# A change to a kernel

A Trainium2 kernel in Tile. Each change is traced through the code before it is run; then its result is given, and at the end why.

## The inputs

From the reference program:

~~~python
D_MODEL = 1024
BATCH = 1
SEQ = 1024
DEPTH = 1
DEC_BATCH = 8
DEC_SEQ = 8
PAST_LEN = 4096
PAGE_SIZE = 128
POOL_WINDOWS = (2, 4, 8, 16)
N_POOL_GROUPS = len(POOL_WINDOWS)
POOL_WIDTH = D_MODEL // 2
POOL_GROUP_DIM = POOL_WIDTH // N_POOL_GROUPS
POOL_STATE = max(POOL_WINDOWS) - 1
ATTN_PATTERNS = ((128, 1), (512, 4), (2048, 16))
N_ATTN_GROUPS = len(ATTN_PATTERNS)
HEAD_DIM = 64
HEADS_PER_GROUP = 4
N_HEADS = N_ATTN_GROUPS * HEADS_PER_GROUP
QKV_WIDTH = N_HEADS * HEAD_DIM
ATTN_OUT_WIDTH = HEADS_PER_GROUP * HEAD_DIM
GATE_WIDTH = D_MODEL
IN_SPLITS = (POOL_WIDTH, POOL_WIDTH + QKV_WIDTH, POOL_WIDTH + 2 * QKV_WIDTH,
             POOL_WIDTH + 3 * QKV_WIDTH, POOL_WIDTH + 3 * QKV_WIDTH + GATE_WIDTH)
IN_WIDTH = POOL_WIDTH + 3 * QKV_WIDTH + 2 * GATE_WIDTH
D_FF = 4 * D_MODEL
QBLOCK = 128
EPS = 1e-6
F32 = jnp.float32
kernel_name = 'gated_pool_dilated_attn_decoder_step'
_drawn_inputs = setup_inputs
def setup_inputs(seed: int = 0) -> dict:
    key = jax.random.key(seed)
    ks = jax.random.split(key, 20)
    nrm = lambda k, shape, sc: jax.random.normal(k, shape, F32) * sc
    return {
        'x_prompt': nrm(ks[0], (BATCH, SEQ, D_MODEL), 1.0),
        'x_sample': nrm(ks[1], (DEC_BATCH, DEC_SEQ, D_MODEL), 1.0),
        'state_pool': nrm(ks[2], (DEPTH, DEC_BATCH, POOL_STATE, POOL_WIDTH), 1.0),
        'cache_kv1': nrm(ks[3], (DEPTH, DEC_BATCH, min(ATTN_PATTERNS[0][0], PAST_LEN), 2, HEADS_PER_GROUP, HEAD_DIM), 1.0),
        'cache_kv2': nrm(ks[4], (DEPTH, DEC_BATCH, min(ATTN_PATTERNS[1][0], PAST_LEN), 2, HEADS_PER_GROUP, HEAD_DIM), 1.0),
        'cache_kv3': nrm(ks[5], (DEPTH, DEC_BATCH, min(ATTN_PATTERNS[2][0], PAST_LEN), 2, HEADS_PER_GROUP, HEAD_DIM), 1.0),
        'ln1': 1.0 + nrm(ks[6], (DEPTH, D_MODEL), 0.02),
        'w_in': nrm(ks[7], (DEPTH, D_MODEL, IN_WIDTH), D_MODEL ** -0.5),
        'q_norm': 1.0 + nrm(ks[8], (DEPTH, N_HEADS, HEAD_DIM), 0.02),
        'k_norm': 1.0 + nrm(ks[9], (DEPTH, N_HEADS, HEAD_DIM), 0.02),
        'pool_lin': nrm(ks[10], (DEPTH, N_POOL_GROUPS, POOL_GROUP_DIM, POOL_GROUP_DIM), POOL_GROUP_DIM ** -0.5),
        'pool_scale': 1.0 + nrm(ks[11], (DEPTH, POOL_WIDTH), 0.02),
        'w_pa': nrm(ks[12], (DEPTH, POOL_WIDTH, D_MODEL), POOL_WIDTH ** -0.5),
        'w_pb': nrm(ks[13], (DEPTH, ATTN_OUT_WIDTH, D_MODEL), ATTN_OUT_WIDTH ** -0.5),
        'w_o': nrm(ks[14], (DEPTH, D_MODEL, D_MODEL), D_MODEL ** -0.5),
        'ln2': 1.0 + nrm(ks[15], (DEPTH, D_MODEL), 0.02),
        'w_up': nrm(ks[16], (DEPTH, D_MODEL, D_FF), D_MODEL ** -0.5),
        'w_down': nrm(ks[17], (DEPTH, D_FF, D_MODEL), D_FF ** -0.5),
    }
def setup_inputs(seed=0):
    import zlib
    import numpy as np
    out = dict(_drawn_inputs(seed))
    spreads = {}
    factors = {'ln1': 2.726, 'q_norm': 8.0, 'k_norm': 3.852, 'pool_scale': 5.874, 'ln2': 9.881}
    for name, (base, spread) in spreads.items():
        noise = np.random.default_rng([zlib.crc32(name.encode()), seed]).standard_normal(out[name].shape)
        drawn = base * np.exp(spread * noise) if base else spread * noise
        out[name] = __import__('jax').numpy.asarray(drawn.astype(out[name].dtype))
    for name, factor in factors.items():
        out[name] = (out[name] * factor).astype(out[name].dtype)
    return out
~~~

## The kernel

This version passes the check below. Parts that the changes do not touch are left out, as marked.

~~~python
from contextlib import ExitStack
import concourse.bass as bass
import concourse.tile as tile
from concourse import mybir
from concourse._compat import with_exitstack
F32 = mybir.dt.float32
F32R = mybir.dt.float32r
AF = mybir.ActivationFunctionType
ALU = mybir.AluOpType
AX = mybir.AxisListType
PSUM = bass.MemoryType.PSUM
DRAM = bass.MemoryType.DRAM
P = 128
D = 1024
SEQ = 1024
NB, NT = 8, 8
TOK = SEQ + NB * NT
KD = D // P
CH = 384
CHUNKS = ((0, 384), (384, 384), (768, 320))
EPS = 1e-6
NEG = -1.0e30
WIN = (128, 512, 2048)
DIL = (1, 4, 16)
HD = 64
KPC = 4
# ... lines 27 to 33 stand in the diff
    v_, s_, g_, t_ = nc.vector, nc.scalar, nc.gpsimd, nc.tensor
    dma = nc.sync.dma_start
    dma_st = nc.sync.dma_start
    def pool(name, bufs=1, **kw):
        return ctx.enter_context(tc.tile_pool(name=name, bufs=bufs, **kw))
    turn = {}
    def rr(p, shape, dt, name, tag, bufs):
        n = turn[p, tag] = turn.get((p, tag), -1) + 1
        return p.tile(shape, dt, name=name, tag=f"{tag}.{n % bufs}", bufs=1)
    cp = pool("const")
# ... lines 44 to 64 left out
    actp = acts.enter_context(tc.tile_pool(name="act", bufs=1, side="right"))
    act_t = [actp.tile([P, KD, TOK], F32R, name=f"act{hl}") for hl in range(2)]
    act = [[t[:, k, :] for k in range(KD)] for t in act_t]
    act4 = [[t[:, k, :].rearrange("p (r l) -> p r l", r=4) for k in range(KD)] for t in act_t]
    R4 = TOK // 4
    def part4(c):
        return slice(CHUNKS[c][0] // 4, (CHUNKS[c][0] + CHUNKS[c][1]) // 4)
    def pieces(c):
        c0, n = CHUNKS[c]
        for q in range(4):
            a, b = max(c0, q * R4), min(c0 + n, (q + 1) * R4)
            if a < b:
                yield slice(a - c0, b - c0), slice(a, b), slice(4 * (a - q * R4) + q, 4 * (b - 1 - q * R4) + q + 1, 4)
# ... lines 78 to 85 left out
    def split(dst_hi, dst_lo, src):
        ins = s_.activation(dst_hi, src, AF.Copy)
        v_.tensor_tensor(dst_lo, src, dst_hi.bitcast(F32), op=ALU.subtract)
        return ins
    def fetch(src, name, a):
        raw = rr(wp, [P, 512], F32, name=f"raw_{name}_{a}", tag="raw", bufs=3)
        dma(raw, src[:, a:a + 512])
        return raw
    coming_up = []
    def ask_ahead():
        for p in coming_up[:3]:
            if p["raw"] is None:
                p["raw"] = fetch(p["src"], p["name"], p["a"])
    def line_up(src, name, *after):
        wt = places[:, place[0] % 3]
        place[0] += 1
        for a, key in zip(range(0, src.shape[1], 512), after):
            coming_up.append(dict(src=src, name=name, a=a, key=key, wt=wt, raw=None))
        ask_ahead()
        return wt
    def feed():
        while coming_up and coming_up[0]["key"] in ends_of:
            p = coming_up.pop(0)
            cs = slice(p["a"], p["a"] + 512)
            ins = split(p["wt"][:, 0, cs], p["wt"][:, 1, cs], p["raw"])
            behind_pe(ins, ends_of[p["key"]])
            if p["a"] + 512 == p["src"].shape[1]:
                throttle.append(ins)
            ask_ahead()
    def panel(src, name, between=None, after=None):
        n = src.shape[1]
        wt = places[:, place[0] % 3]
        place[0] += 1
        for a in range(0, n, 512):
            raw = fetch(src, name, a)
            if between is not None:
                between(a // 512)
            ins = split(wt[:, 0, a:a + 512], wt[:, 1, a:a + 512], raw)
            if after is not None:
                behind_pe(ins, after[a // 512])
        throttle.append(ins)
        return wt
    def by_k(wt, kb=KD):
# ... lines 129 to 134 left out
    def gemm(out, n_k, lhs, rhs, by_k=False, middle=None):
# ... lines 136 to 139 left out
        for j, (a, b, k) in enumerate(terms):
            last_mm[0] = t_.matmul(out, lhs(a, k), rhs(b, k), start=(j == 0), stop=(j == len(terms) - 1))
            if middle and j == len(terms) // 2 - 1:
                middle()
    dp = pool("dram", space=DRAM)
    o_d = [None] + [dp.tile([P, 4, 2, R4 - 16], F32, name=f"o_d{g}") for g in (1, 2)]
    st_d = [None] + [dp.tile([SEQ, 8], F32, name=f"st_d{g}") for g in (1, 2)]
    amix_d = dp.tile([P, 4, 4, R4], F32, name="amix_d")
    attn_d = dp.tile([P, 2, 4, R4], F32, name="attn_d")
    mix_d = [dp.tile([P, 2, 6, CH], F32, name=f"mix_d{c}") for c in range(3)]
    r_d = dp.tile([TOK], F32, name="r_d")
# ... lines 151 to 156 stand in the diff
    acc_p = accs.enter_context(tc.tile_pool(name="acc", bufs=1, space=PSUM))
    spare, held = [0], [0]
    def bank(name):
        held[0] = (held[0] + 1) % 4
        return acc_p.tile([P, 512], F32, name=name, tag=f"acc.{held[0]}", bufs=1)
    def short(name):
        spare[0] = (spare[0] + 1) % 4
        if spare[0] == 4:
            return acc_p.tile([P, 512], F32, name=name, tag="acc.3", bufs=1)
# ... lines 166 to 170 left out
    def spread(dg, r, c, out):
        n = CHUNKS[c][1]
        v_.tensor_tensor(dg, ident.unsqueeze(1).to_broadcast([P, 3, P]),
                         r[:, 3 * c:3 * c + 3].unsqueeze(2).to_broadcast([P, 3, P]), op=ALU.mult)
        t_.matmul(out[:, :n], ones, dg.rearrange("p b t -> p (b t)")[:, :n], start=True, stop=True)
    ctx.enter_context(tc.manual_schedule(engines={mybir.EngineType.PE}))
    pb, pb2, psm, psm2 = ExitStack(), ExitStack(), ExitStack(), ExitStack()
    pa, px, pam = ExitStack(), ExitStack(), ExitStack()
    xp = pa.enter_context(tc.tile_pool(name="pooling", bufs=1, side="right", reuse_waits="tile"))
    ap0 = pb.enter_context(tc.tile_pool(name="att0", bufs=1, reuse_waits="tile"))
    xq = px.enter_context(tc.tile_pool(name="xp", bufs=1, reuse_waits="tile"))
# ... lines 182 to 185 left out
    ps = px.enter_context(tc.tile_pool(name="ps_a", bufs=1, space=PSUM))
    rb_s = xp.tile([P, TOK], F32, name="rb_s")
    smp_t = ap0.tile([P, KD, 2 * NS], F32R, name="smp_t", tag="smp")
    def sample_rows():
        for s in range(2):
            for k in range(KD):
                behind_pe(v_.tensor_copy(smp_t[:, k, s * NS:(s + 1) * NS].rearrange("p (l r) -> p l r", r=4),
                                         act4[s][k][:, :, SEQ // 4:].bitcast(F32).rearrange("p r l -> p l r")))
    xs = {}
    def load_x(c, j):
        c0, n = CHUNKS[c]
        x = rr(xq, [P, 2, CH], F32, name=f"xs{c}_{j}", tag="xs", bufs=12)
        if c + j == 0:
            dma(x[:, 0, :n], i["xT"][:, 0, c0:c0 + n])
            dma(cols, i["cols"])
        else:
            dma(x[:, :, :n], i["xT"][:, 2 * j:2 * j + 2, c0:c0 + n])
        xs[c, "t", j] = x[:, :, :n]
        for k in range(2):
            xs[c, 2 * j + k] = x[:, k, :n]
    def square_x(c):
        t = [xs[c, "t", j] for j in range(4)]
        for j in (3, 0, 1, 2):
            behind_pe(s_.activation(t[j], t[j], AF.Square))
        for j in range(3):
            g_.tensor_tensor(t[3], t[3], t[j], op=ALU.add)
    def split_x(c, k):
        c0, n = CHUNKS[c]
        hi, lo = (act4[s][k][:, :, part4(c)] for s in range(2))
        x = xs[c, k].rearrange("p (l r) -> p r l", r=4)
        s_.activation(hi, x, AF.Copy, scale=ln1[:, k:k + 1])
        v_.scalar_tensor_tensor(lo, x, ln1[:, k:k + 1], hi.bitcast(F32), op0=ALU.mult, op1=ALU.subtract)
    def first(j):
        if j:
            load_x(0, j)
        else:
            dma(xs[0, 1], i["xT"][:, 1, :CH])
# ... lines 223 to 227 left out
    def pool_input(ja, wt, c, middle=None):
        c0, n = CHUNKS[c]
        pts = [acc_tile(f"a{2 * ja + m}_{c}") for m in range(2)]
        for k in range(0, KD, 2):
            for p, (a, b) in enumerate(PASSES):
                for m in range(2):
                    for kk in (k, k + 1):
                        last_mm[0] = t_.matmul(
                            pts[m][:, :n], wt[:, a, kk, m * P:(m + 1) * P], act4[b][kk][:, :, part4(c)],
                            start=(p == 0 and kk == 0), stop=(p == 2 and kk == KD - 1))
# ... lines 238 to 240 left out
    def pool_evac(ja, c, pts):
        c0, n = CHUNKS[c]
        for m in range(2):
            ext = exts[2 * ja + m]
            npr = min(n, SEQ - c0)
            s_.copy(ext[:, 15 + c0:15 + c0 + npr].rearrange("p (l r) -> p l r", r=4),
                    from4(pts[m][:, :n])[:, :npr // 4])
            if npr < n:
                new = from4(pts[m][:, :n])[:, npr // 4:].rearrange("p (t q) r -> p q r t", q=2)
                for q in range(2):
                    s_.copy(ext[:, L:].rearrange("p (b t) -> p b t", b=NB)[:, 4 * q:4 * q + 4, 15:], new[:, q])
# ... lines 252 to 255 left out
    for _ in range(12):
# ... lines 257 to 259 left out
    def x_sums(c):
        n = CHUNKS[c][1]
        rt = [rr(ps, [P, 1], F32, name=f"rt{c}_{b}", tag="rt", bufs=3) for b in range(3)]
        for b in range(3):
            w = min(P, n - b * P)
            for k in range(2):
                t_.matmul(rt[b][:w], xs[c, 6 + k][:, b * P:b * P + w], ones[:, :1], start=(k == 0), stop=(k == 1))
        for b in range(3):
            w = min(P, n - b * P)
            col = slice(3 * c + b, 3 * c + b + 1)
            v_.tensor_scalar(xms[:w, col], rt[b][:w], 1.0 / D, EPS, op0=ALU.mult, op1=ALU.add)
            g_.tensor_tensor(rtok[0][:w, col], xms[:w, col], mhalf[:w, :1], op=ALU.pow)
            v_.tensor_scalar(xeps[0][:w, col], xms[:w, col], EPS, None, op0=ALU.mult)
    def x_spread(c):
# ... lines 274 to 276 left out
        s_.copy(as4(rb_s)[:, :, part4(c)], bc[:, :n].rearrange("p (l q) -> p q l", q=4))
    def by_residue():
# ... lines 279 to 281 left out
        for g, w in ((2, 16), (1, 32)):
# ... lines 283 to 291 left out
            v_.tensor_tensor(mv, X.to_broadcast([P, 8, w]), run.unsqueeze(1).to_broadcast([P, 8, w]), op=ALU.mult)
            moves.append((g, n, mv, to))
        yield
        for g, n, mv, to in moves:
# ... lines 296 to 300 left out
            g_.tensor_tensor(rtok[g][:, :8], xg, mhalf, op=ALU.pow)
            v_.tensor_scalar(xeps[g][:, :8], xg, EPS, None, op0=ALU.mult)
    v_.memset(rtok[0], 0.0)
    for c in range(3):
# ... lines 305 to 311 left out
        if c < 2:
            for k in range(KD):
# ... lines 314 to 318 left out
    dma(cst, i["consts"])
    v_.tensor_scalar(wqs, wqc, HD ** -0.5, None, op0=ALU.mult)
    dma(states, i["stateT"].rearrange("g p b t -> p g (b t)"))
    kn = win("kn")[:, :P]
    for g in range(3):
        dma(kn[2 * g:2 * g + 2], i["qk_norm"][g, 1].rearrange("(j d) -> j d", j=2))
    open_ext(2)
    open_ext(3)
    for c in range(3):
# ... lines 328 to 331 left out
        if c == 1:
# ... lines 333 to 335 left out
            v_.tensor_tensor(wqk, wqs, wk, op=ALU.mult)
# ... lines 337 to 339 left out
    later = []
    def soon(*fs):
        if fs:
            later.append(lambda: (fs[0](), soon(*fs[1:])))
    def flush():
        while later:
            later.pop(0)()
    soon(lambda: next(moving, None), lambda: x_spread(0), lambda: x_spread(1), lambda: x_spread(2),
         lambda: dma_st(r_d.unsqueeze(0), rb_s[:1]))
    def pooling(g, res):
# ... lines 350 to 353 left out
        behind_pe(s_.copy(smp[:, :, :15], old))
        behind_pe(v_.tensor_tensor(run, run, as4(rb_s)[:, :, :SEQ // 4], op=ALU.mult))
        for q in range(2):
            new = smp[:, 4 * q:4 * q + 4, 15:]
            v_.tensor_tensor(new, new, as4(rb_s)[:, :, SEQ // 4 + q::2], op=ALU.mult)
        cur, w = ext, 1
        for st in range(g + 1):
            yield
            if st == 0:
                behind_pe(s_.copy(ends[:, g], ext[:, SEQ:SEQ + 15]))
                behind_pe(s_.copy(old, smp[:, :, 8:]))
            nxt = win(f"win{g}_{st}")
            lo = 2 * w - 1
            behind_pe(v_.tensor_tensor(nxt[:, lo:], cur[:, lo:], cur[:, lo - w:LS - w], op=ALU.add))
# ... lines 368 to 371 left out
        behind_pe(v_.tensor_tensor(fx[:, :w - 1], ssum[:, :w - 1], icnt[:, :w - 1], op=ALU.mult))
        v_.tensor_tensor(a[:, :w - 1], fx[:, :w - 1], a[:, :w - 1], op=ALU.subtract)
        v_.scalar_tensor_tensor(a[:, w - 1:], ssum[:, w - 1:], 1.0 / w, a[:, w - 1:], op0=ALU.mult, op1=ALU.subtract)
# ... lines 375 to 401 left out
    ap1 = pb.enter_context(tc.tile_pool(name="att1", bufs=1, reuse_waits="tile"))
    ap = pb.enter_context(tc.tile_pool(name="att", bufs=1, reuse_waits="tile"))
    ps = pb.enter_context(tc.tile_pool(name="ps_b", bufs=1, space=PSUM, reuse_waits="tile"))
    amp = pam.enter_context(tc.tile_pool(name="amix", bufs=1, reuse_waits="tile"))
    lin = amp.tile([P, 4, P], F32, name="lin")
    dma(lin, i["lin"])
    active, waiting, cool = [], [], [0]
# ... lines 409 to 419 left out
    def step():
# ... lines 421 to 430 left out
        if waiting and cool[0] <= 0:
            r = waiting.pop(0)
# ... lines 433 to 439 left out
        return qk, rr(ap, [P, 256], F32, name=f"v{name}", tag="v", bufs=4)
# ... lines 441 to 451 left out
        for s, copy in ((1, s_.copy), (0, v_.tensor_copy)):
# ... lines 453 to 457 left out
    def qkv_part(g, wts, blk, name, tiles, js, middle=None):
# ... lines 459 to 463 left out
        js = sorted(js, key=lambda j: wts[j])
        N = 256 * len(js)
        at = places[:, wts[js[0]]:wts[js[-1]] + 1:max(1, wts[js[-1]] - wts[js[0]])]
# ... lines 467 to 483 left out
        if js[0] < 2:
            ms = rr(ap1, [P, 8], F32, name=f"ms{name}_{js[0]}", tag="ms", bufs=4)
            r = rr(ap1, [P, 8], F32, name=f"mr{name}_{js[0]}", tag="mr", bufs=4)
            H = 4 * len(js)
# ... lines 488 to 507 left out
    def transposed(g, src, name, dst, w, n=P):
# ... lines 509 to 514 left out
    def attention(g, b, keys, qT, name):
# ... lines 516 to 520 left out
        for hp in range(2):
            for j, (kT, _) in enumerate(keys):
                for e in range(2):
                    rows = slice(e * HD, (e + 1) * HD)
# ... lines 525 to 575 left out
        v_.tensor_tensor(e, over(mm), nm, op=ALU.subtract)
        s_.activation(e, e, AF.Exp)
        v_.tensor_tensor(w, e, den, op=ALU.mult)
        v_.tensor_reduce(mm, w.rearrange("p b g h -> p b h g"), axis=AX.X, op=ALU.add)
        v_.reciprocal(mm, mm)
        v_.tensor_tensor(w, e, over(mm), op=ALU.mult)
# ... lines 582 to 587 left out
        v_.tensor_tensor(oc[0], oc[0], oc[1], op=ALU.add)
        v_.tensor_tensor(oc[0], oc[0], oc[2], op=ALU.add)
# ... lines 590 to 598 left out
        for _ in range(3 if u == 3 else 2):
# ... lines 600 to 618 left out
    kept = {}
# ... lines 620 to 627 left out
        kept[g, b] = (qkT, vt)
        yield
        start(attend_rest(g, b), (g, b))
    def attend_rest(g, b):
# ... lines 632 to 639 left out
        if g:
            if b % 2:
                behind_pe(dma_st(o_d[g][:, b // 2].rearrange("p j l -> p (j l)"), oc))
            if b == 7:
                if g == 2:
                    src, dst = sta[2].rearrange("p r c -> p (r c)"), st_d[2].rearrange("(l r) c -> l (r c)", r=8)
                else:
                    src, dst = sta[1].rearrange("p (x q) c -> p x (q c)", x=2), st_d[1].rearrange("(x l q) c -> l x (q c)", x=2, q=4)
# ... lines 648 to 656 left out
    def piece(kv, j, name):
        t = rr(sp1, [P, KPC, 256], F32, name=f"pc{name}", tag="pc", bufs=2)
        src = i["cache_kv3"]
# ... lines 660 to 664 left out
    def sample_own_keys(qs):
        g = 2
        sc = sp1.tile([P, 65, 4], F32, name="sc", tag="sc")
        js = range(0, 64, KPC)
# ... lines 669 to 685 left out
        v_.tensor_tensor(sc, sc, nm.unsqueeze(1).to_broadcast([P, 65, 4]), op=ALU.add)
# ... lines 687 to 707 left out
    def sample_shared_keys(g, qk, vt):
# ... lines 709 to 731 left out
        def prepare(n):
# ... lines 733 to 740 left out
            for h in range(4):
                rows = slice((h % 2) * HD, (h % 2 + 1) * HD)
# ... lines 743 to 847 left out
        for _ in range(8 if g else 2):
# ... lines 849 to 852 left out
        for _ in range(3):
# ... lines 854 to 873 left out
        v_.tensor_tensor(e, e, mm.unsqueeze(1).to_broadcast([P, 3, 4]), op=ALU.mult)
# ... lines 875 to 891 left out
    def sample_block(g, b, qk, vt):
        rows = o[f"kv{g + 1}_sample"][WIN[g] - NT:].rearrange("t b c -> (t b) c")
        new = new_d.rearrange("t b c -> (t b) c")
        for dst, src in ((rows[:, :256], qk[:64, 256:]), (rows[:, 256:], vt[:64])) + (
                () if g < 2 else ((new[:, :512], qk[:64]), (new[:, 512:], vt[:64]))):
            soon(lambda dst=dst, src=src: behind_pe(dma_st(dst, src)))
        if g < 2:
            start(sample_shared_keys(g, qk, vt), (g, "s"), now=True)
    def prompt_block(g, b, qk, vt):
# ... lines 901 to 908 left out
        if dst is not None:
            kw = rr(ap, [P, 256], F32, name=f"kw{g}_{b}", tag="kw", bufs=1)
            behind_pe(v_.tensor_tensor(kw, qk[:, 256:], wrow, op=ALU.mult))
            soon(lambda: (behind_pe(dma_st(dst[:, :256], kw)), behind_pe(dma_st(dst[:, 256:], vt))))
        start(attend(g, b, qk, vt), (g, "in", b), now=True)
    for g in (2, 1, 0):
        nq = i["qk_norm"]
        if g == 1:
            assert ("p", 3) in done
# ... lines 918 to 920 left out
            ap2 = pb2.enter_context(tc.tile_pool(name="att2", bufs=1, reuse_waits="tile"))
            sp1 = psm.enter_context(tc.tile_pool(name="smp1", bufs=1, side="right", reuse_waits="tile"))
            np_ = psm2.enter_context(tc.tile_pool(name="nat", bufs=1, side="right", reuse_waits="tile"))
            sp = psm2.enter_context(tc.tile_pool(name="smp2", bufs=1, side="right", reuse_waits="tile"))
# ... lines 925 to 930 left out
            v_.tensor_scalar(wT, ident.unsqueeze(1).to_broadcast([P, 2, P]), 0.0, None, op0=ALU.mult)
# ... lines 932 to 935 left out
            for hf in range(2):
                dma(qs[64 * hf:64 * hf + 64], new_d.rearrange("t b c -> (t b) c"))
            wq = sp1.tile([P, 2, 256], F32, name="wq", tag="ss")[:, 0]
            dma(wq, bass.AP(tensor=nq.tensor, offset=nq.offset + 2 * 512, ap=[[0, P], [1, 256]]))
            v_.scalar_tensor_tensor(qs[:, :256], wq, HD ** -0.5, qs[:, :256], op0=ALU.mult, op1=ALU.mult)
# ... lines 941 to 943 left out
        if g == 2:
            dma(wrow, src_w)
# ... lines 946 to 950 left out
        for blks in ((8, 0), (1,), (2,), (3,), (4,), (5,)) + (((6, 7),) if g else ((6,), (7,))):
            if g and 6 in blks:
                next_wts = [(place[0] + j) % 3 for j in range(3)]
                for j, after in enumerate((((7, 0), (6, 1), (6, 1), (7, 1)), ((7, 1), (6, 2), (6, 2), (7, 2)), ((7, 2),) * 4)):
# ... lines 955 to 958 left out
            for js in (((0, 1), (2,)) if blks[0] in (1, 2, 3, 4, 5) else ((0,), (1,), (2,))):
                for b in blks:
                    own = g < 2 and b < 8 and (g, b, js) not in ((1, 7, (1,)), (1, 6, (2,)), (1, 7, (2,)))
# ... lines 962 to 969 left out
                    wide = len(js) == 2
                    qkv_part(g, wts, b, f"{g}_{b}", tiles[b], js, middle if wide else None)
# ... lines 972 to 974 left out
                    if g < 2 and b == 8 and 0 in js:
                        dma(wrow, src_w)
                    if g == 0 and b == 8 and 2 in js:
# ... lines 978 to 982 left out
                    if 2 in js:
                        (sample_block if b == 8 else prompt_block)(g, b, *tiles[b])
                if g == 2 and 2 in js and 8 in blks:
# ... lines 986 to 988 left out
    assert {(0, "s"), (1, "s"), (0, "keys"), (1, "back")} <= done
# ... lines 990 to 993 left out
    gp = pc.enter_context(tc.tile_pool(name="gates", bufs=1, side="right", reuse_waits="tile"))
    rb_g = gp.tile([P, TOK], F32, name="rb_g")
    dma(rb_g, bass.AP(tensor=r_d.tensor, offset=r_d.offset, ap=[[0, P], [1, TOK]]))
    last = []
    units = [(c, m) for c in range(3) for m in range(2)]
    def gate(x, d, c, m, wt, bufs):
        c0, n = CHUNKS[c]
        pg = acc_tile(f"pg{x}{d}_{c}_{m}")
        gemm(pg[:, :n], KD, lambda s, k: wt[:, s, k, m * P:(m + 1) * P], lambda s, k: act[s][k][:, c0:c0 + n],
             middle=step)
        t = rr(gp, [P, CH], F32, name=f"sg{x}{d}_{c}_{m}", tag=f"sg{x}", bufs=bufs)
        v_.tensor_tensor(t[:, :n], pg[:, :n], rb_g[:, c0:c0 + n], op=ALU.mult)
        sigmoids.append(lambda: behind_pe(s_.activation(t[:, :n], t[:, :n], AF.Sigmoid)))
        if ab is not None:
            for f in [sigmoids.pop(0) for _ in range(min(2, len(sigmoids)))]:
                f()
        marks.append(last_mm[0])
# ... lines 1011 to 1015 left out
    def branches():
        nonlocal ab, abp, psc
# ... lines 1018 to 1020 left out
        abp = pc.enter_context(tc.tile_pool(name="ab", bufs=1, reuse_waits="tile"))
        psc = pc.enter_context(tc.tile_pool(name="ps_c", bufs=1, space=PSUM, reuse_waits="tile"))
        ab = abp.tile([P, 2, 6, TOK], F32R, name="ab")
        for c0, n in ((0, 512), (512, 512), (1024, 64)):
            cs = slice(c0, c0 + n)
            for ks in [slice(k, k + 1) for k in range(6)] if n == 512 else [slice(0, 4), slice(4, 6)]:
# ... lines 1027 to 1029 left out
                src = amix_d[:, ks] if ks.start < 4 else attn_d[:, ks.start - 4:ks.stop - 4]
                dma(raw, src.rearrange("p k q l -> p k (q l)")[:, :, cs])
                split(ab[:, 0, ks, cs], ab[:, 1, ks, cs], raw)
    def early(x, d, wt, n):
        ts = []
        for c, m in units[n]:
            ts.append(gate(x, d, c, m, wt, 12 if x == "a" else 3))
            if ab is None and not active and not waiting:
# ... lines 1038 to 1040 left out
    sga0 = early("a", 0, wga, slice(0, 2))
    wga1 = by_k(panel(i["w_in"][12], "ga1", after=marks[1:2] * 4))
    sga0 += early("a", 0, wga, slice(2, 5))
    wgb = by_k(panel(i["w_in"][15], "gb0", after=marks[4:5] * 4))
    sga0 += early("a", 0, wga, slice(5, 6))
    sga1 = early("a", 1, wga1, slice(0, 6))
    sgb0 = early("b", 0, wgb, slice(0, 3))
    while active or waiting:
        step()
    if ab is None:
        branches()
    while sigmoids:
        sigmoids.pop(0)()
    for d in range(4):
# ... lines 1055 to 1061 left out
        for u, (c, m) in enumerate(units):
            c0, n = CHUNKS[c]
            cs = slice(c0, c0 + n)
            ms = slice(m * P, (m + 1) * P)
# ... lines 1066 to 1073 left out
            v_.tensor_tensor(ga[:, :n], pa_[:, :n], ga[:, :n], op=ALU.mult)
            v_.tensor_tensor(gb[:, :n], pb_[:, :n], gb[:, :n], op=ALU.mult)
            v_.tensor_tensor(ga[:, :n], ga[:, :n], gb[:, :n], op=ALU.add)
            if d < 3:
                st = rr(abp, [P, 2, CH], F32R, name=f"mx{name}", tag="mx", bufs=1)
                split(st[:, 0, :n], st[:, 1, :n], ga[:, :n])
                dma_st(mix_d[c][:, :, 2 * d + m, :n], st[:, :, :n].bitcast(F32))
            else:
                last.append((c, m, ga))
                if m == 1:
                    c0 = CHUNKS[c][0]
                    for _, j, t in last:
                        split(*(act[s][6 + j][:, c0:c0 + n] for s in range(2)), t[:, :n])
                    last.clear()
                    for s in range(2):
                        g_.dma_start(act_t[s][:, :6, c0:c0 + n], mix_d[c][:, s, :, :n])
    pc.close()
    accs.close()
    psx = ctx.enter_context(tc.tile_pool(name="ps_x", bufs=1, space=PSUM, reuse_waits="tile"))
    def right(name):
        stack = ExitStack()
        return stack, stack.enter_context(tc.tile_pool(name=name, bufs=1, side="right", reuse_waits="tile"))
    def half(j):
        return slice(j * H, (j + 1) * H)
    def two(t):
        return t.rearrange("p (c n) -> p c n", c=2)
    def by_token(t, j):
        return t.rearrange("p (l q) -> p q l", q=4)[:, 2 * j:2 * j + 2, :]
    def xtile(name):
        return rr(psx, [P, 2, 512], F32, name, "x", 4)
    def xs_of(x):
        return x[:, :, :Q]
    def plane(s, a, j):
        return act_t[s][:, 4 * a:4 * a + 4, half(j)]
    y1s, y1p = right("y1")
# ... lines 1109 to 1115 stand in the diff
    v_.memset(hr, 0.0)
    rbs = {}
    def norm_sums(j):
        rt = xtile(f"rth{j}")[:, 0, :5]
        for b in range(5):
            w = min(P, H - b * P)
            t_.matmul(rt[:w, b:b + 1], sqa[j][:, b * P:b * P + w], ones[:, :1], start=True, stop=True)
        for b, w in ((slice(0, 4), P), (slice(4, 5), H % P)):
            col = slice(5 * j + b.start, 5 * j + b.stop)
            v_.tensor_scalar(hms[:w, col], rt[:w, b], 1.0 / D, EPS, op0=ALU.mult, op1=ALU.add)
            g_.tensor_tensor(hr[:w, col], hms[:w, col], mhalf[:w, b], op=ALU.pow)
    def norm_spread(j):
        dg = np_p.tile([P, 5, P], F32, name=f"dg{j}", tag="dg")
        rbs[j] = xtile(f"bc{j}")
        v_.tensor_tensor(dg, ident.unsqueeze(1).to_broadcast([P, 5, P]),
                         hr[:, 5 * j:5 * j + 5].unsqueeze(2).to_broadcast([P, 5, P]), op=ALU.mult)
        flat = dg.rearrange("p b t -> p (b t)")
        for c in range(2):
            t_.matmul(rbs[j][:, c, :Q], ones, flat[:, c * Q:(c + 1) * Q], start=True, stop=True)
    def normed(k, j):
        v_.scalar_tensor_tensor(two(y[j][k]), two(y[j][k]), ln2[:, k:k + 1], xs_of(rbs[j]), op0=ALU.mult, op1=ALU.mult)
    def first_half(k):
        split(act[0][k][:, half(0)], act[1][k][:, half(0)], y[0][k])
        dma_st(u_d[k], y[0][k])
    todo = []
    place[0] += (2 - (place[0] + 8)) % 3
    for j in range(2):
        for d in range(4):
            wt = by_k(panel(i["w_o"][d], f"o{j}{d}"))
            xr = rr(hq_p, [P, 2, TOK], F32, name=f"xr{j}{d}", tag="xr", bufs=2)
            dma(xr, i["xT"][:, 2 * d:2 * d + 2])
            for m in range(2):
                kk = 2 * d + m
                po = xtile(f"ph{kk}_{j}")
                for c in range(2):
                    cs = slice(j * H + c * Q, j * H + (c + 1) * Q)
                    gemm(po[:, c, :Q], KD, lambda s, k: wt[:, s, k, m * P:(m + 1) * P], lambda s, k: act[s][k][:, cs])
                    if todo:
                        todo.pop(0)()
                v_.tensor_tensor(two(y[j][kk]), xs_of(po), by_token(xr[:, m, :], j), op=ALU.add)
                dma_st(h_d[kk][:, half(j)], y[j][kk])
                if kk == 0:
                    s_.activation(sqa[j], y[j][kk], AF.Square)
                else:
                    sq = rr(hq_p, [P, H], F32, name=f"hq{kk}_{j}", tag="hq", bufs=2)
# ... lines 1161 to 1167 stand in the diff
    y0s.close()
    hqs.close()
# ... lines 1170 to 1176 stand in the diff
    marks_f = []
    spot = [0, 0]
    def raw_tile(name):
        return rr(wq, [P, 2 * (H + 512)], F32, name=f"raw_{name}", tag="raw", bufs=2)
    def sum_tile(name):
        return rr(wp, [P, 512], F32, name=f"sm_{name}", tag="raw", bufs=3)
    def put(t, src, shaped=False):
        view = (lambda a: a.rearrange("p (k n) -> p k n", n=P)) if shaped else (lambda a: a)
        ins = s_.activation(view(t[:, 0]), src, AF.Copy)
        v_.tensor_tensor(view(t[:, 1]), src, view(t[:, 0]).bitcast(F32), op=ALU.subtract)
        marks_f.append(ins)
        return t
    def put_up(src, shaped=False):
        spot[0] += 1
        return put(up_spots[spot[0] % 5], src, shaped)
    def put_down(w, z):
        spot[1] += 1
        at = (8704, 0, 2112, 4224, 6336)[spot[1] % 5]
        return (put(spots[:, at:at + 1024].rearrange("p (s n) -> p s n", s=2), w),
                put(spots[:, at + 1024:at + 2112].rearrange("p (s n) -> p s n", s=2), z))
    def version(hi, lo):
        return lambda s, k, c: (hi, lo)[s][:, k, c * Q:(c + 1) * Q]
    B = {"11": version(plane(0, 0, 0), plane(1, 0, 0)), "21": version(plane(0, 1, 0), plane(1, 1, 0)),
         "22": version(plane(0, 1, 1), plane(1, 1, 1))}
    by4 = lambda n: spots[:, n:n + 4 * H].rearrange("p (k n) -> p k n", k=4)
    sums_at = {1: (plane(0, 0, 1), plane(1, 0, 1)), 2: (by4(0), by4(2176)), 3: (by4(4352), by4(6528))}
# ... lines 1203 to 1236 stand in the diff
        y1s.close()
        up2s, up2 = right("up2")
    def products(x, A, Bv, first):
        for c in range(2):
            terms = [(a, b, k) for a, b in PASSES for k in range(4)]
# ... lines 1242 to 1248 stand in the diff
        load, prep, mm, post = queue[-1]
        queue[-1] = (load, prep, mm, lambda: (post(), f()))
    def run(ahead=3, load_ahead=9):
        n_load = n_prep = 0
        got = {}
        for n in range(len(queue)):
            while n_load < min(len(queue), n + load_ahead):
                if queue[n_load][0]:
                    queue[n_load][0]()
                n_load += 1
            while n_prep < min(len(queue), n + ahead):
                got[n_prep] = queue[n_prep][1]()
# ... lines 1261 to 1266 stand in the diff
    def load_panel(f):
        raws[f] = raw_tile(f"u{f}")
        for a in range(0, 2048, 512):
            dma(raws[f][:, a:a + 512], i["w_up"][f][:, a:a + 512])
    def load_first(f):
        if f % 2 == 0:
            raws["first", f // 2] = raw_tile(f"uf{f}")
        for a in range(2):
            dma(first_quarter(f, a).rearrange("p (k n) -> p k n", k=4),
                i["w_up"][f].rearrange("p (k n) -> p k n", k=8)[:, 4 * a:4 * a + 4, :P])
    def first_quarter(f, a):
# ... lines 1278 to 1286 stand in the diff
        q = {}
        def xt():
            q["x"] = xtile(f"pz{f}")
            return q["x"]
        def weights(m, a):
# ... lines 1292 to 1302 stand in the diff
            firsts[f][1] = t
        def p1():
            step(lambda: weights(0, 0), lambda A: products(xt(), A, B["11"], True), first_post,
# ... lines 1306 to 1314 stand in the diff
                q["x5"] = q["x"]
# ... lines 1316 to 1322 stand in the diff
                v_.tensor_tensor(two(t), two(t), xs_of(q["x"]), op=ALU.add)
                q["u2"] = t
            step(lambda: summed(2, by_tile(sums[1]), quarter(f, 0, 0), ALU.subtract),
                 lambda A: products(xt(), A, B["T2"], True), post)
        def p7():
            def post():
# ... lines 1329 to 1335 stand in the diff
                 lambda A: products(xt(), A, B["T3"], True), post)
        def p3():
            def post():
                z12 = temp(5, f)
                v_.tensor_tensor(two(z12), two(q["u2"]), xs_of(q["x5"]), op=ALU.add)
# ... lines 1341 to 1351 stand in the diff
                 lambda A: products(q["x5"], A, B["22"], False), post)
        def p4():
            def post():
                z21 = q["u2"]
                v_.tensor_tensor(two(z21), two(z21), xs_of(q["x7"]), op=ALU.add)
# ... lines 1357 to 1363 stand in the diff
    groups = [group(f, f < FIRST) for f in range(NG)]
    for f in range(FIRST):
        groups[f][0]()
        if f == 0:
            then(lambda: norm_sums(1))
        groups[f][2]()
        if f == 0:
            then(lambda: (norm_spread(1), make_versions()))
    for f in range(NG):
# ... lines 1373 to 1427 stand in the diff
        def of(f, i_, j_):
            return i["w_down"][f][:, j_ * 1024 + i_ * 512:j_ * 1024 + i_ * 512 + 512]
        def parts(f):
            raw = q[f - f % 2]
# ... lines 1432 to 1441 stand in the diff
            if p == 4:
                dma(kept[1, f], of(f, 1, 1))
            elif p == 1:
                dma(kept[2, f], of(f, 0, 0))
            elif p != 6:
                dma(w, of(f, *((1, 0) if p in (5, 7) else (0, 1))))
            dma(z, z_d[f, :, ZI[p], :])
        def prep(f):
            w, z = parts(f)
            if p in (4, 1):
                w = kept[1 if p == 4 else 2, f]
# ... lines 1453 to 1466 stand in the diff
            if f == 0:
                q["x"] = [xtile(f"pd{p}_{t}") for t in range(4)]
            for t in range(4):
                for c in range(2):
                    for n, (a, b) in enumerate(PASSES):
                        t_.matmul(q["x"][t][:, c, :Q], A[:, a, t * P:(t + 1) * P], Z[:, b, c * Q:(c + 1) * Q],
                                  start=(f == 0 and n == 0), stop=(f == NG - 1 and n == 2))
        for f in range(NG):
            step(lambda f=f: prep(f), lambda AZ, f=f: mm(f, AZ),
# ... lines 1476 to 1480 left out
    for g, n_rows in ((2, 60), (1, 63), (0, 60)):
        src, dst = i[f"cache_kv{g + 1}"], o[f"kv{g + 1}_sample"]
        for w in range(0, WIN[g] - NT, n_rows):
            cut = lambda t, a: t[a:a + n_rows].rearrange("w b c -> w (b c)").rearrange("w (x c) -> (w x) c", x=2)
            shifts.append((cut(dst, w), cut(src, w + NT)))
    late = throttle[13:] + marks_f[:-20]
    for n, (d, a) in enumerate(shifts):
        ins = g_.dma_start(d, a)
        tc.add_manual_dep(ins.ins, late[n * len(late) // len(shifts)].ins.name,
                          mybir.DependencyInfo(mybir.DependencyClass.Sync, mybir.DependencyReason.DATA), reason="pace")
def _constants(np):
    q, k = np.arange(128)[:, None], np.arange(128)[None, :]
    z = lambda ok: np.where(ok, 0.0, NEG)
    parts = [
# ... lines 1495 to 1502 left out
    for r in (1, 4):
        new = j - 128
        ok = np.where(j < 128, j * r + t % r >= t, (new <= t) & ((t - new) % r == 0))
        parts.append(z(ok))
    parts += [
# ... lines 1508 to 1510 left out
    return np.ascontiguousarray(np.concatenate(parts, axis=1).astype(np.float32))
_OUTS = {
    "yT": (1024, 1088), "pool_prompt": (4, 128, 15), "pool_sample": (4, 128, 8, 15),
# ... lines 1514 to 1542 left out
def _outputs(np, r):
    c = np.ascontiguousarray
    y = r["yT"].T
# ... lines 1546 to 1574 left out
~~~

## The check

Each version is built for the chip and then run in the instruction-level simulator with its race detector on. The run must end, and the outputs must be finite and agree with the reference within bounds. A version can fail by a data race, a semaphore race, a deadlock, NaN or inf, wrong values, a read of memory that it has not written, or a refusal by the build. The simulator fills memory that was never written with NaN and refuses most reads of bytes that still belong to an earlier tile. Tile gives a tile its slot at its first write; tiles of one tag take their slots in the order in which the code first writes them, while other ready work may be reordered; a deadlock over slots is found when the kernel is built.

## Change 1, to the kernel above

~~~diff
--- before.py
+++ after.py
@@ -27,7 +27,7 @@
 H = TOK // 2
 Q = TOK // 4
 NG = 16
-FIRST = 3
+FIRST = 5
 @with_exitstack
 def decoder_step(ctx, tc, i, o):
     nc = tc.nc
@@ -151,6 +151,7 @@
     h_d = dp.tile([KD, P, TOK], F32, name="h_d")
     u_d = dp.tile([KD, P, H], F32, name="u_d")
     z_d = dp.tile([NG, P, 7, H], F32, name="z_d")
+    p_d = dp.tile([FIRST, P, H], F32, name="p_d")
     new_d = dp.tile([NT, NB, 768], F32, name="new_d")
     so_d = [dp.tile([NT, NB, 4, 66], F32, name=f"so_d{g}") for g in range(2)]
     accs = ExitStack()
@@ -1109,7 +1110,8 @@
     nps, np_p = right("hn")
     hqs, hq_p = right("hq")
     y0s, y0p = right("y0")
-    y = [[pool_.tile([P, H], F32, name=f"y{j}_{k}") for k in range(KD)] for j, pool_ in enumerate((y0p, y1p))]
+    fours = [[pool_.tile([P, 4, H], F32, name=f"y{j}_{a}") for a in range(2)] for j, pool_ in enumerate((y0p, y1p))]
+    y = [[fours[j][k // 4][:, k % 4] for k in range(KD)] for j in range(2)]
     sqa = [np_p.tile([P, H], F32, name=f"sqa{j}") for j in range(2)]
     hms = np_p.tile([P, 10], F32, name="hms")
     hr = np_p.tile([P, 10], F32, name="hr")
@@ -1161,7 +1163,8 @@
                     s_.activation(sq, y[j][kk], AF.Square)
                     v_.tensor_tensor(sqa[j], sqa[j], sq, op=ALU.add)
         if j == 0:
-            todo += [lambda: norm_sums(0), lambda: norm_spread(0)]
+            wait = lambda: None
+            todo += [wait, wait, lambda: norm_sums(0), wait, lambda: norm_spread(0)]
             todo.append(lambda: [normed(k, 0) for k in range(KD)])
             todo += [lambda k=k: first_half(k) for k in range(KD)]
     assert not todo
@@ -1170,7 +1173,7 @@
     wq = pool("wq", reuse_waits="tile")
     ups = ExitStack()
     up = ups.enter_context(tc.tile_pool(name="up", bufs=1, reuse_waits="tile"))
-    up2s = up2 = op = None
+    up2s = up2 = op = parked = running = None
     spots = places.rearrange("p a s n -> p (a s n)")
     apart = [up.tile([P, 2, 512], F32R, name=f"apart{n}") for n in range(2)]
     up_spots = [spots[:, 8704 + 1024 * n:9728 + 1024 * n].rearrange("p (s n) -> p s n", s=2) for n in range(3)] + apart
@@ -1203,34 +1206,35 @@
     def make_versions():
         nonlocal up2s, up2
         nps.close()
-        fours = ups.enter_context(tc.tile_pool(name="t4", bufs=1, reuse_waits="tile"))
-        sums_at[4] = tuple(fours.tile([P, 4, H], F32R, name=f"t4_{s}") for s in range(2))
+        fours_t = ups.enter_context(tc.tile_pool(name="t4", bufs=1, reuse_waits="tile"))
+        sums_at[4] = tuple(fours_t.tile([P, 4, H], F32R, name=f"t4_{s}") for s in range(2))
         res, rep = right("again")
-        u12, u22 = y[1][:4], y[1][4:]
-        def again(k):
-            t = rr(rep, [P, H], F32, name=f"re{k}", tag="re", bufs=4)
-            dma(t, u_d[k])
-            return t
-        def parts(n, k, f):
-            hi, lo = (t[:, k, :] for t in sums_at[n])
-            split(hi, lo, f)
-        u11 = [again(k) for k in range(4)]
+        u12, u22 = fours[1]
+        u11 = rep.tile([P, 4, H], F32, name="u11")
+        pairs = (slice(0, 2), slice(2, 4))
+        def minus(out, a, b):
+            for k in pairs:
+                v_.tensor_tensor(out[:, k], a[:, k], b[:, k], op=ALU.subtract)
+        def parts(hi, lo, f):
+            for k in pairs:
+                split(hi[:, k], lo[:, k], f[:, k])
+        for k in range(4):
+            dma(u11[:, k], u_d[k])
         for k in range(4):
             normed(k, 1)
-            v_.tensor_tensor(u11[k], u12[k], u11[k], op=ALU.subtract)
-            parts(1, k, u11[k])
+        minus(u11, u12, u11)
+        parts(*sums_at[1], u11)
+        for k in range(4, 8):
+            normed(k, 1)
+        minus(u11, u22, u11)
+        parts(*sums_at[2], u11)
+        minus(u12, u22, u12)
+        parts(*sums_at[3], u12)
+        parts(plane(0, 1, 1), plane(1, 1, 1), u22)
         for k in range(4):
-            normed(4 + k, 1)
-            split(act[0][4 + k][:, half(1)], act[1][4 + k][:, half(1)], u22[k])
-            g_.tensor_tensor(u12[k], u22[k], u12[k], op=ALU.subtract)
-            v_.tensor_tensor(u22[k], u22[k], u11[k], op=ALU.subtract)
-            parts(2, k, u22[k])
-        u21 = [again(4 + k) for k in range(4)]
-        for k in range(4):
-            parts(3, k, u12[k])
-        for k in range(4):
-            g_.tensor_tensor(u21[k], u21[k], u22[k], op=ALU.subtract)
-            parts(4, k, u21[k])
+            dma(u12[:, k], u_d[4 + k])
+        minus(u12, u12, u11)
+        parts(*sums_at[4], u12)
         for n in range(1, 5):
             B[f"T{n}"] = version(*sums_at[n])
         res.close()
@@ -1242,7 +1246,7 @@
             for n, (a, b, k) in enumerate(terms):
                 t_.matmul(x[:, c, :Q], A[:, a, k * P:(k + 1) * P], Bv(b, k, c),
                           start=(first and n == 0), stop=(n == len(terms) - 1), skip_group_check=not first)
-    queue = []
+    queue, later = [], []
     def step(prep, mm, post, load=None):
         queue.append((load, prep, mm, post))
     def then(f):
@@ -1261,6 +1265,8 @@
                 n_prep += 1
             queue[n][2](got.pop(n))
             queue[n][3]()
+            if later:
+                later.pop(0)()
     raws, sums, firsts = {}, {}, {}
     def quarter(f, m, a):
         return raws[f][:, :2048].rearrange("p (k n) -> p k n", k=8)[:, 4 * a:4 * a + 4, m * P:(m + 1) * P]
@@ -1278,9 +1284,12 @@
         n = (f % 2 * 2 + a) * 512
         return raws["first", f // 2][:, n:n + 512]
     def temp(n, name):
-        return rr(up if n < 3 else up2, [P, H], F32, name=f"t{n}_{name}", tag=f"t{n}", bufs=FIRST if n < 3 else 1)
+        return rr(up if n < 3 else up2, [P, H], F32, name=f"t{n}_{name}", tag=f"t{n}", bufs=2 if n < 3 else 1)
+    def park(n, name):
+        return rr(up, [P, H], F32, name=f"e{n}_{name}", tag=f"e{n}", bufs=1)
     def relu_squared(t):
-        v_.scalar_tensor_tensor(t, t, 0.0, t, op0=ALU.max, op1=ALU.mult)
+        s_.activation(t, t, AF.Relu)
+        s_.activation(t, t, AF.Square)
     def store_z(f, n, t):
         dma_st(z_d[f, :, n, :], t)
     def group(f, early):
@@ -1292,11 +1301,13 @@
             return put_up(first_quarter(f, a)) if early and m == 0 else put_up(quarter(f, m, a), True)
         by_tile = lambda t: t.rearrange("p (k n) -> p k n", n=P)
         def first_post():
-            t = temp(1, f)
+            t = (park if early else temp)(1, f)
             firsts[f] = [t, None, q["x"]]
             s_.copy(two(t), xs_of(q["x"]))
+            if early:
+                dma_st(p_d[f], t)
         def second_post():
-            t = temp(2, f)
+            t = (park if early else temp)(2, f)
             s_.activation(two(t), xs_of(firsts[f][2]), AF.Relu)
             s_.activation(t, t, AF.Square)
             store_z(f, 0, t)
@@ -1306,9 +1317,14 @@
                  (lambda: load_first(f)) if early else (lambda: load_panel(f)))
         def p2():
             step(lambda: weights(0, 1), lambda A: products(firsts[f][2], A, B["21"], False), second_post)
+        def back():
+            load_panel(f)
+            for n, src in ((1, p_d[f]), (2, z_d[f, :, 0, :])):
+                firsts[f][n - 1] = temp(n, f"again{f}")
+                dma(firsts[f][n - 1], src)
         def summed(n, a, b, op):
             sums[n] = sum_tile(f"{n}_{f}")
-            g_.tensor_tensor(by_tile(sums[n]), a, b, op=op)
+            v_.tensor_tensor(by_tile(sums[n]), a, b, op=op)
             return put_up(sums[n])
         def p5():
             def post():
@@ -1316,7 +1332,7 @@
                 q["s5"] = temp(4, f)
                 s_.copy(two(q["s5"]), xs_of(q["x"]))
             step(lambda: summed(1, quarter(f, 1, 0), quarter(f, 1, 1), ALU.add),
-                 lambda A: products(xt(), A, B["T1"], True), post, (lambda: load_panel(f)) if early else None)
+                 lambda A: products(xt(), A, B["T1"], True), post, back if early else None)
         def p6():
             def post():
                 t = firsts[f][0]
@@ -1329,7 +1345,7 @@
                 q["x7"] = q["x"]
                 u3 = temp(3, f)
                 v_.tensor_tensor(two(u3), two(q["u2"]), xs_of(q["x"]), op=ALU.add)
-                g_.tensor_tensor(q["s5"], u3, q["s5"], op=ALU.add)
+                v_.tensor_tensor(q["s5"], u3, q["s5"], op=ALU.add)
                 relu_squared(q["s5"])
                 store_z(f, 2, q["s5"])
             step(lambda: summed(3, quarter(f, 0, 0), quarter(f, 1, 0), ALU.subtract),
@@ -1341,11 +1357,11 @@
                 relu_squared(z12)
                 t1, t2 = temp(3, f"t1_{f}"), temp(6, f)
                 z11, z22 = firsts[f][1], q["s5"]
-                g_.tensor_tensor(t1, z12, z11, op=ALU.subtract)
+                v_.tensor_tensor(t1, z12, z11, op=ALU.subtract)
                 store_z(f, 3, t1)
                 v_.tensor_tensor(t2, z22, t1, op=ALU.subtract)
                 store_z(f, 4, t2)
-                g_.tensor_tensor(z12, z22, z12, op=ALU.subtract)
+                v_.tensor_tensor(z12, z22, z12, op=ALU.subtract)
                 store_z(f, 5, z12)
                 q["t2"] = t2
             step(lambda: summed(4, quarter(f, 0, 1), by_tile(sums[2]), ALU.subtract),
@@ -1357,7 +1373,7 @@
                 relu_squared(z21)
                 store_z(f, 1, z21)
                 t4 = temp(7, f)
-                g_.tensor_tensor(t4, z21, q["t2"], op=ALU.subtract)
+                v_.tensor_tensor(t4, z21, q["t2"], op=ALU.subtract)
                 store_z(f, 6, t4)
             step(lambda: weights(1, 1), lambda A: products(q["x7"], A, B["T4"], False), post)
         return p1, p5, p2, p6, p7, p3, p4
@@ -1373,55 +1389,54 @@
         for n, p in enumerate(groups[f]):
             if f >= FIRST or n not in (0, 2):
                 p()
-    kept, acs, vws, hs, rows = {}, {}, {}, {}, {}
+    kept, hs, rows = {}, {}, {}
     def turn_over():
-        nonlocal op
+        nonlocal op, parked, running
         ups.close()
         up2s.close()
         acts.close()
         op = ctx.enter_context(tc.tile_pool(name="down", bufs=1, side="right", reuse_waits="tile"))
+        parked, running = (op.tile([P, 4, H], F32, name=n) for n in ("parked", "running"))
         for n in (1, 2):
             for f in range(NG):
                 kept[n, f] = op.tile([P, 512], F32, name=f"kept{n}_{f}")
     then(turn_over)
-    def out_row(t, kt, tag):
-        rows[kt] = op.tile([P, TOK], F32, name=f"row{kt}", tag=f"{tag}.{t}")
-    def finish_row(kt, x, js):
-        for j in js:
-            if x is None:
-                s_.copy(by_token(rows[kt], j), two(hs[kt][:, half(j)]))
-            else:
-                v_.tensor_tensor(by_token(rows[kt], j), two(hs[kt][:, half(j)]), xs_of(x), op=ALU.add)
+    def adds(kt, j, src):
+        return lambda: v_.tensor_tensor(hs[kt][:, half(j)], hs[kt][:, half(j)], src, op=ALU.add)
+    def row_half(kt, j, src):
+        v_.tensor_tensor(by_token(rows[kt], j), two(hs[kt][:, half(j)]), src, op=ALU.add)
+    def new_row(kt):
+        rows[kt] = op.tile([P, TOK], F32, name=f"row{kt}", tag=f"row.{kt % 4}")
+    def row_done(kt):
+        dma_st(o["yT"][kt * P:(kt + 1) * P], rows[kt])
     def post_down(p, xs):
+        assert not later
         for t in range(4):
             x = xs_of(xs[t])
-            if p == 2:
-                acs[t] = op.tile([P, 2, H], F32, name=f"ac{t}", tag=f"ac.{t}")
-                vws[t] = op.tile([P, 2, H], F32, name=f"vw{t}", tag=f"vw.{t}")
-                s_.copy(two(acs[t][:, 0]), x)
-            if p == 4:
-                s_.copy(two(acs[t][:, 1]), x)
+            v, w = parked[:, t], running[:, t]
+            if p in (2, 4):
+                kt = t if p == 2 else 4 + t
+                v_.tensor_tensor(two(hs[kt][:, half(0)]), two(hs[kt][:, half(0)]), x, op=ALU.add)
             if p == 1:
-                s_.copy(two(vws[t][:, 1]), x)
-                v_.tensor_tensor(two(acs[t][:, 0]), two(acs[t][:, 0]), x, op=ALU.add)
+                s_.copy(two(w), x)
+                later.append(adds(t, 0, w))
             if p == 5:
-                s_.copy(two(vws[t][:, 0]), x)
+                s_.copy(two(v), x)
+                later.extend((adds(t, 1, v), adds(4 + t, 1, v)))
             if p == 6:
-                a, c, v, w = acs[t][:, 0], acs[t][:, 1], vws[t][:, 0], vws[t][:, 1]
                 v_.tensor_tensor(two(w), two(w), x, op=ALU.add)
-                g_.tensor_tensor(v, v, w, op=ALU.add)
-                g_.tensor_tensor(c, c, w, op=ALU.add)
-                for kt, j, s in ((t, 0, a), (t, 1, v), (4 + t, 0, c), (4 + t, 1, v)):
-                    (g_ if j else v_).tensor_tensor(hs[kt][:, half(j)], hs[kt][:, half(j)], s, op=ALU.add)
-                out_row(t, 4 + t, "ac")
-                out_row(t, t, "vw")
-                finish_row(t, None, (0,))
+                later.extend((adds(4 + t, 0, w), adds(t, 1, w), adds(4 + t, 1, w)))
             if p == 7:
-                finish_row(4 + t, xs[t], (0, 1))
-                dma_st(o["yT"][(4 + t) * P:(5 + t) * P], rows[4 + t])
+                s_.copy(two(v), x)
+                new_row(4 + t)
+                later.append(lambda t=t, v=v: row_half(4 + t, 0, two(v)))
+                later.append(lambda t=t, v=v: (row_half(4 + t, 1, two(v)), row_done(4 + t)))
             if p == 3:
-                finish_row(t, xs[t], (1,))
-                dma_st(o["yT"][t * P:(t + 1) * P], rows[t])
+                row_half(t, 1, x)
+                row_done(t)
+        if p == 7:
+            for t in range(4):
+                later.append(lambda t=t: (new_row(t), s_.copy(by_token(rows[t], 0), two(hs[t][:, half(0)]))))
     ZI = {2: 1, 4: 6, 1: 0, 5: 3, 6: 4, 7: 5, 3: 2}
     def down_stage(p):
         q = {}
@@ -1432,10 +1447,10 @@
             at = f % 2 * (H + 512)
             return raw[:, at:at + 512], raw[:, at + 512:at + 512 + H]
         def load(f):
-            if f == 0 and p == 5:
-                for kt in range(KD):
-                    hs[kt] = op.tile([P, TOK], F32, name=f"hs{kt}")
-                    dma(hs[kt], h_d[kt])
+            if p == 2 and f >= KD:
+                kt = f - KD
+                hs[kt] = op.tile([P, TOK], F32, name=f"hs{kt}")
+                dma(hs[kt], h_d[kt])
             if f % 2 == 0:
                 q[f] = raw_tile(f"d{p}_{f}")
             w, z = parts(f)
@@ -1453,14 +1468,14 @@
             elif p in (5, 6):
                 k1 = kept[1, f]
                 if p == 5:
-                    g_.tensor_tensor(k1, w, k1, op=ALU.add)
+                    v_.tensor_tensor(k1, w, k1, op=ALU.add)
                 else:
-                    g_.tensor_tensor(k1, k1, kept[2, f], op=ALU.subtract)
+                    v_.tensor_tensor(k1, k1, kept[2, f], op=ALU.subtract)
                 w = k1
             elif p == 7:
-                g_.tensor_tensor(w, kept[2, f], w, op=ALU.subtract)
+                v_.tensor_tensor(w, kept[2, f], w, op=ALU.subtract)
             elif p == 3:
-                g_.tensor_tensor(w, w, kept[1, f], op=ALU.subtract)
+                v_.tensor_tensor(w, w, kept[1, f], op=ALU.subtract)
             return put_down(w, z)
         def mm(f, AZ):
             A, Z = AZ
~~~

### Trace

1. Hunks in the diff's order.
- `FIRST` goes from 3 to 5.
- DRAM tile `p_d` [5, P, H] is added.
- `y` becomes views of four [P, 4, H] tiles.
- `todo` gains three no-ops.
- `parked` and `running` become names.
- `make_versions` works on four-row tiles in pairs; `u11` is one tile.
- `later` is rebound, and `run` pops one entry per step.
- `temp` 1 and 2 get 2 buffers; `park` adds tags e1 and e2.
- `relu_squared` moves to ScalarE. Early groups store to `p_d` and reload in `back`.
- Several `g_` adds become `v_`.
- The down stage drops `acs`/`vws`, adds into `hs` progressively, and loads `hs` in stage 2.

2. Space. H = 544, so an [P, H] fp32 tile is 2176 bytes. Pool `up` held 3 + 3 such tiles for t1 and t2; now it holds 2 + 2 + 1 + 1, again six. The "re" tag had four buffers of 2176, and `u11` is 8704. The `y` total is unchanged. In "down", the ac and vw tags were 8 × 4352 = 34816. Now parked plus running is 17408 and row.0 to row.3 is 17408, the same 34816. No growth anywhere in SBUF.

3. `todo`. The list is 5 + 1 + 8 = 14 entries. Pops happen once per (d, m, c) for j = 1, 16 in all, so `assert not todo` holds. At kk=0 the two no-ops go; at kk=1 `norm_sums(0)` and a no-op; at kk=2 `norm_spread(0)`, then the eight `normed`. `rbs[0]` is written before `normed` reads it. The last `first_half(7)` is the 14th pop, before `y0s.close()`. The j=1 products read `act` in half(1), while `first_half` writes half(0).

4. `make_versions` arithmetic. Let S1 = u12 − u11. Before: T2 = u22 − S1, T3 = u22 − u12, T4 = u21 − T2. Now `minus(u11, u12, u11)` gives S1, `minus(u11, u22, u11)` gives T2 in u11, and `minus(u12, u22, u12)` gives T3. After T3 is split, u12 is reloaded from `u_d[4 + k]` and becomes u21 − T2. Is u22 still intact for version "22"? It is no longer overwritten, and `parts(plane(0, 1, 1), plane(1, 1, 1), u22)` reads it after `normed(4..7, 1)`. The names resolve: the inner pool is `fours_t`, so `fours[1]` is the outer pair. Pair slices are [P, 2, 544] on both sides. In-place operands coincide exactly. Each `normed` has only one PSUM tensor input.

5. Queue indices. Early steps are p1(f) = 2f and p2(f) = 2f + 1, steps 0 to 9. Group 0's rest is 10 to 14, group 1 is 15 to 19, group 4 is 30 to 34, and p1(5) is 35. A load for step k runs at n = k − 8, before that n's products. So `back` of f runs at n = 5f + 2: 2, 7, 12, 17, 22. `second_post` of f runs at n = 2f + 1: 1, 3, 5, 7, 9. For f = 0 that is 1 < 2; for f = 4, 9 < 22. Hence both DRAM stores and the assignment `firsts[f][1] = t` precede the reload in code, and `back` is not overwritten by a late post. Both DRAM areas are Tile tiles, so the store-to-load dependency is tracked. The Trainium skill's DMA page says that the same queue does not order two DMAs; the dependency's semaphore is what orders them.

6. What do the reloads hold? `p_d[f]` is the PSUM value after products "11", copied before "21" accumulates. That is the value that p6 formerly read from t1. `z_d[f, :, 0, :]` is z11 after Relu and Square, what p3 reads. `store_z(f, 0, t)` is its only printed writer. The values match.

7. Slots of t1. Turns: f=0 slot 0, f=1 slot 1, f=2 slot 0 (n=12), f=3 slot 1 (n=17), f=4 slot 0 (n=22), f=5 slot 1 (step 35). At n=12 the new tile's first write stands in the code before group 0's last use of the old one, z21 in step 14. Can that close a cycle? The DMA for f=2 waits for step 14's post and store. Step 14 needs PE steps 12 to 14, raw 0 and up2 temps, none of which needs the f=2 reload; that is first needed at step 21. The SP stores are ready work that may pass a DMA without a slot. Only PE has a manual order, and its order is by step. No cycle. The same form is in the raw tiles of the down stage, loaded nine ahead with two buffers, including in-place writes to `w` at p = 7.

8. Raw slots: uf0→0, uf2→1, uf4→0, u0→1, u1→0, u2→1. uf4 waits for the preps of steps 0 to 3, and its readers are the preps of steps 8 and 9. Only the half that f=4 writes is read. It closes.

9. PSUM ring of four. Step 0 takes x2, `rth1` x3, `bc1` x0, p1(1) x1, p1(2) x2, p1(3) x3, p1(4) x0. The last waits for all eight `normed(k, 1)`. Those sit on DVE; what stands among them waits for `u_d` loads and w_o products, all earlier than step 8. The slot therefore frees. "T1" is first used at step 10, after `make_versions` at n=1.

10. `later`. `run` and `post_down` see the new binding. Stage pushes are p1: 4, p5: 8, p6: 12, p7: 8 + 4 = 12, each drained within 16 steps, so `assert not later` holds. Lambdas bind `t` and `v` as defaults, and `adds` binds by argument. The stage order lies in left-out lines; `ZI` lists 2, 4, 1, 5, 6, 7, 3, and the old code, too, created `acs` at 2 before using it at 4.

11. Down sums. hs[t] half 0 gets x2 + x1; half 1 gets x5 + (x1+x6), then x3 in the row. hs[4+t] half 0 gets x4 + (x1+x6), then x7 in the row; half 1 gets x5 + (x1+x6), then x7 in the row. These equal the old a, v, c plus x7 and x3. `running` is rewritten at p6, 32 steps after its p1 value was queued for adding. `parked` is rewritten at p7 after x5's adds. `new_row(t)` reuses row.t only after `row_done(4 + t)`.

12. `hs` loading. For p = 2, f = 8 the load runs at n = S, the first down step, one after `turn_over` created `op`. kt = 7 loads at f = 15, at n = S + 7, and `post_down(2, …)` comes at S + 15. Writers exist under those names before any read.

13. Operands. The moved `v_` operations have SBUF inputs on full partitions; `row_half(t, 1, x)` and the p = 2 and 4 adds have one PSUM input. ScalarE Relu then Square gives max(t, 0)², equal to the old max(t, 0)·t.

14. Weighing. No fault is found. The riskiest new access is the reload into `temp(1)` and `temp(2)` ahead of group f − 2's last uses; it is closed by n = 5f + 2 > 2f + 1 and by slot release following every accessor of the old tile. The forecast is that the version passes, with remaining doubt over slot scheduling and the left-out stage loop.

Verdict before the run: it passes the check (chance of passing: 86 in 100).

### Result

The version passed the check.

## Why change 1 passed

A near version deadlocked:

~~~text
DeadlockException: Deadlock detected!
Tile t2_again1_9071 (needed by I-9072, InstDMACopy from kernel.py::1322) is waiting for a slot of tag 't2.1' of pool 'up' (bufs=1); all of that tag's slots are held by t2_again0_8912.
Tile t1_3_9061 (needed by I-9062, InstTensorCopy from kernel.py::1304) is waiting for a slot of tag 't1.1' of pool 'up' (bufs=1); all of that tag's slots are held by t1_again0_8910.
Tile raw_u2_9228 (needed by I-9229, InstDMACopy from kernel.py::1276) is waiting for a slot of tag 'raw.1' of pool 'wq' (bufs=1); all of that tag's slots are held by raw_u0_8905.
[cut]
~~~

From that version to this one:

~~~diff
--- before.py
+++ after.py
@@ -1285,5 +1285,7 @@
         return raws["first", f // 2][:, n:n + 512]
     def temp(n, name):
-        return rr(up if n < 3 else up2, [P, H], F32, name=f"t{n}_{name}", tag=f"t{n}", bufs=3 if n < 3 else 1)
+        return rr(up if n < 3 else up2, [P, H], F32, name=f"t{n}_{name}", tag=f"t{n}", bufs=2 if n < 3 else 1)
+    def park(n, name):
+        return rr(up, [P, H], F32, name=f"e{n}_{name}", tag=f"e{n}", bufs=1)
     def relu_squared(t):
         s_.activation(t, t, AF.Relu)
@@ -1300,5 +1302,5 @@
         by_tile = lambda t: t.rearrange("p (k n) -> p k n", n=P)
         def first_post():
-            t = temp(1, f)
+            t = (park if early else temp)(1, f)
             firsts[f] = [t, None, q["x"]]
             s_.copy(two(t), xs_of(q["x"]))
@@ -1306,5 +1308,5 @@
                 dma_st(p_d[f], t)
         def second_post():
-            t = temp(2, f)
+            t = (park if early else temp)(2, f)
             s_.activation(two(t), xs_of(firsts[f][2]), AF.Relu)
             s_.activation(t, t, AF.Square)
~~~

The place most easily broken is the slot ring of `t1` while early groups run ahead. `back` for group f runs at n = 5f + 2 (2, 7, 12, ...), and `first_post` at n = 2f (0, 2, ..., 8). In the near version both drew from one ring of 3: t1_0 slot 0, t1_again0 slot 1 (n=2, loads before posts), t1_1 slot 2, t1_2 slot 0, t1_3 slot 1. That is the message's `t1_3_9061` waiting for 't1.1' held by `t1_again0_8910`. That tile is the `u2` and z21 buffer, live until p4 of group 0, step 14. The copy into t1_3 reads the bank into which step 7's products accumulate. PE has a manual order, so step 7 blocks step 14: a cycle. The message names the slots; the PE link comes from the code.

`t = (park if early else temp)(1, f)` prevents it. Early tiles take e1 and e2, freed by short-lived readers and the `p_d` or `z_d` store, and until group 5 only reloads use the `t1` and `t2` rings of `temp`. Then again2 at n=12 waits for step 14, but is first needed at step 21. `t2_again1` waiting for 't2.1' follows the same ring count. That wait and `raw_u2` are likely consequences, since the output is cut. The deciding rule, one tile per ring slot until its last accessor, comes from message and code.

On a chip. No chip run of this version is shown, and a pass in the simulator leaves that open.

The trace in hindsight. The forecast was right. Step 7 decided it for the reloads: slots 0, 1, 0, 1, 0 and then 1 for group 5, again0 released after step 14, again2 needed at step 21, all confirmed by recount. The gap is the early side: step 2 counts the `park` tiles only for space, and no step asks why they leave the `temp` ring or when e1 and e2 are released, though that is what the near run turns on. Step 14 names reloading ahead of group f − 2's last uses as riskiest, but cites the code order n = 5f + 2 > 2f + 1 and slot release, both of which the near version had too. The pass settles the doubt over slot scheduling and, for the simulator, the stage order that steps 10 and 11 took from left-out lines.

To carry over. When reloads issued several steps ahead share a slot ring with tiles written in a fixed engine order, number every allocation in code order and check that no earlier-needed tile lands on a slot held by a reload whose last use comes later.
